# A change to a kernel

A Trainium2 kernel in raw Bass. Each change is traced through the code before it is run; then its result is given, and at the end why.

## The inputs

From the reference program:

~~~python
D_MODEL = 1024
BATCH = 1
SEQ = 1024
DEPTH = 2
GRID_W = 64
CTX_LEN = 256
N_HEADS = 8
N_KV_HEADS = 2
HEAD_DIM = 64
GROUP = N_HEADS // N_KV_HEADS
ATTN_W = N_HEADS * HEAD_DIM
KV_W = N_KV_HEADS * HEAD_DIM
SHORT_W = 512
SHORT_K = 3
CONF_W = 512
CONF_K = 31
N_BRANCH = 3
Q_BLOCK = 128
ROPE_THETA = 10000.0
RMS_EPS = 1e-6
LN_EPS = 1e-5
SPLIT_SIZES = (ATTN_W, KV_W, KV_W, ATTN_W,
               SHORT_W, SHORT_W, SHORT_W, SHORT_W,
               CONF_W, CONF_W, CONF_W,
               N_BRANCH * D_MODEL)
D_IN = sum(SPLIT_SIZES)
K_LO = ATTN_W
V_HI = ATTN_W + 2 * KV_W
kernel_name = "hybrid_gqa_shortconv_conformer_dit_block"
_drawn_inputs = setup_inputs
def setup_inputs(seed: int = 0) -> dict:
    key = jax.random.key(seed)
    ks = jax.random.split(key, 24)
    f32 = jnp.float32
    beta = (8.0 * DEPTH) ** -0.25
    def nrm(k, shape, scale):
        return jax.random.normal(k, shape, f32) * scale
    return {
        "x": nrm(ks[0], (BATCH, SEQ, D_MODEL), 1.0),
        "c": nrm(ks[1], (BATCH, D_MODEL), 1.0),
        "ctx": nrm(ks[2], (BATCH, CTX_LEN, D_MODEL), 1.0),
        "c_ctx": nrm(ks[3], (D_MODEL,), 1.0),
        "w_mod": nrm(ks[4], (DEPTH, D_MODEL, 3 * D_MODEL), D_MODEL ** -0.5),
        "b_mod": nrm(ks[5], (DEPTH, 3 * D_MODEL), 0.02),
        "w_in": nrm(ks[6], (DEPTH, D_MODEL, D_IN), D_MODEL ** -0.5),
        "q_gain": 1.0 + nrm(ks[7], (DEPTH, HEAD_DIM), 0.02),
        "k_gain": 1.0 + nrm(ks[8], (DEPTH, HEAD_DIM), 0.02),
        "w_proj_attn": nrm(ks[9], (DEPTH, ATTN_W, D_MODEL), beta * ATTN_W ** -0.5),
        "w_short_conv": nrm(ks[10], (DEPTH, SHORT_K, SHORT_W), SHORT_K ** -0.5),
        "w_proj_short": nrm(ks[11], (DEPTH, SHORT_W, D_MODEL), beta * SHORT_W ** -0.5),
        "w_conf_dw": nrm(ks[12], (DEPTH, CONF_K, CONF_W), CONF_K ** -0.5),
        "b_conf_dw": nrm(ks[13], (DEPTH, CONF_W), 0.02),
        "conf_ln_g": 1.0 + nrm(ks[14], (DEPTH, CONF_W), 0.02),
        "conf_ln_b": nrm(ks[15], (DEPTH, CONF_W), 0.02),
        "w_proj_conf": nrm(ks[16], (DEPTH, CONF_W, D_MODEL), beta * CONF_W ** -0.5),
        "b_proj_conf": nrm(ks[17], (DEPTH, D_MODEL), 0.02),
        "w_out": nrm(ks[18], (DEPTH, D_MODEL, D_MODEL), beta * D_MODEL ** -0.5),
        "post_ln_g": 1.0 + nrm(ks[19], (DEPTH, D_MODEL), 0.02),
        "post_ln_b": nrm(ks[20], (DEPTH, D_MODEL), 0.02),
    }
def setup_inputs(seed=0):
    import zlib
    import numpy as np
    out = dict(_drawn_inputs(seed))
    spreads = {}
    factors = {'ctx': 8.0,
     'c_ctx': 6.027,
     'b_mod': 6.147,
     'q_gain': 8.0,
     'k_gain': 8.0,
     'b_conf_dw': 8.0,
     'conf_ln_g': 58.661,
     'conf_ln_b': 53.441,
     'b_proj_conf': 35.364}
    for name, (base, spread) in spreads.items():
        noise = np.random.default_rng([zlib.crc32(name.encode()), seed]).standard_normal(out[name].shape)
        drawn = base * np.exp(spread * noise) if base else spread * noise
        out[name] = __import__('jax').numpy.asarray(drawn.astype(out[name].dtype))
    for name, factor in factors.items():
        out[name] = (out[name] * factor).astype(out[name].dtype)
    return out
~~~

## The kernel

This version passes the check below. Parts that the changes do not touch are left out, as marked.

~~~python
from contextlib import ExitStack
import numpy as np
import concourse.bass as bass
from concourse import mybir
F32 = mybir.dt.float32
F32R = mybir.dt.float32r
ACT = mybir.ActivationFunctionType
ALU = mybir.AluOpType
AX_X = mybir.AxisListType.X
P = 128
D = 1024
KD = D // P
LAT, CTX = 1024, 256
TALL = LAT + CTX
NTOK = TALL // P
DEPTH = 2
GRID_W = 64
HD = 64
NKV = 2
W3 = 512
KW = W3 // P
SHORT_K, CONF_K = 3, 31
SPAD, CPAD = SHORT_K // 2, CONF_K // 2
ALPHA = (2.0 * DEPTH) ** 0.25
# ... lines 25 to 28 left out
TL = [TALL] + [LAT] * (DEPTH - 1)
# ... lines 30 to 41 left out
I_QKV, I_G, I_ZA, I_CONF, I_SHORT, I_ZC, I_M, I_OUT, NJ = 0, 6, 30, 34, 42, 58, 62, 86, 102
N_PRE = 8
J0 = [0, NJ + N_PRE]
GRP = 512
V_PG, V_PB, V_BPC, V_CG, V_CB, V_BDW = 0, 8, 16, 24, 28, 32
V_WS = 36
V_WC = V_WS + KW * SHORT_K
V_BM = V_WC + KW * CONF_K
# ... lines 50 to 57 stand in the diff
PT0 = (1024, 3072)
S0 = 1536
O0 = 3584
TAPS = [t for t in range(CONF_K) if t != CPAD]
N_TAP = KW * len(TAPS)
TAPS_CONF, TAPS_SH, TAPS_SB = 12, 8, 10
def chunks(n):
    return [(c, min(512, n - c)) for c in range(0, n, 512)]
def segs(T):
# ... lines 67 to 79 stand in the diff
    return [(n + i, c, m) for i, (c, m) in enumerate(op_cols(l, op))]
def last_piece(l, op):
    return pieces(l, op)[-1][0]
def qkv_width(l, i):
    return TALL if i in (0, 5) else TL[l]
def wide(i):
    return W3 if I_M <= i < I_OUT else D
# ... lines 87 to 89 left out
def is_kept(n):
    l, i = tile_of(n)
    return l == DEPTH - 1 and i >= I_OUT + KD
# ... lines 93 to 97 left out
def gate_chunks(l):
    return [(g, c, m) for g in range(N_G) for c, m in chunks(TL[l]) if l == 0 or g < N_G - N_PRE or c >= GRP]
# ... lines 100 to 106 left out
def att_units(l):
    u = [(t, g, 0, NTOK) for t in range(LAT // P) for g in range(NKV)]
    if TL[l] > LAT:
# ... lines 110 to 153 left out
def fill_table(l):
# ... lines 155 to 160 left out
    for key, n in points:
        want += 512 * n
        first = at
# ... lines 164 to 176 left out
class Steps:
    def __init__(self, eng, sem):
        self.eng, self.sem, self.n = eng, sem, 0
    def done(self, ins):
        ins.then_inc(self.sem, 1)
        self.n += 1
        self.eng.wait_ge(self.sem, self.n)
def build(nc, hT_in, cvec, wmod, w8, w4, vecs, gains, rope, ident_in, outT):
    with ExitStack() as ctx:
# ... lines 186 to 200 left out
        HALF = KD * B5
        Uh = at("Uh", [P, KD, TALL], F32R, rU)
        Ul = at("Ul", [P, KD, TALL], F32R, rU + HALF)
        ACC = [at(f"ACC{l}", [P, KD, t], F32, rU) for l, t in enumerate(TL)]
        Mh = [at(f"Mh{l}", [P, KD, t], F32R, rU) for l, t in enumerate(TL)]
        YAh = [at(f"YAh{l}", [P, KW, t], F32R, rU + HALF) for l, t in enumerate(TL)]
        YAl = [at(f"YAl{l}", [P, KW, t], F32R, rU + HALF + KW * t * 4) for l, t in enumerate(TL)]
        Ml = [at(f"Ml{l}", [P, KD, t], F32R, rU + HALF) for l, t in enumerate(TL)]
# ... lines 209 to 219 left out
        stgP = [at(f"stgP{i}", [P, GRP], F32, rY + 4 * B5 + i * 2048) for i in range(N_PRE)]
        wmB = [at(f"wmB{i}", [P, D], F32, rY + i * 4096) for i in range(KD)]
        qo = at("qo", [P, NTOK, W3], F32, rX)
        cosT = [at("cosT0", [P, TALL], F32, rX), at("cosT1", [P, TALL], F32, rE + 2 * EW * 4)]
        sinT = [at("sinT0", [P, TALL], F32, rX + B5), at("sinT1", [P, TALL], F32, rE + 3 * EW * 4)]
        kT = at("kT", [P, NKV, TALL], F32R, rX + 20480)
        Vt = at("Vt", [P, NTOK, NKV, P], F32R, rX + 30720)
# ... lines 227 to 232 stand in the diff
        qd = [at(f"qd{i}", [P, 4, 2, HD], F32, rE + 4096 + i * 2048) for i in range(2)]
        qTh = [at(f"qTh{i}", [P, 512], F32R, rE + 8192 + i * 2048) for i in range(2)]
        qTl = [at(f"qTl{i}", [P, 512], F32R, rE + 12288 + i * 2048) for i in range(2)]
        ob = at("ob", [P, 512], F32, rE + 16384)
        PTh = [at(f"PTh{i}", [P, 512], F32R, rE + 18432 + i * 2048) for i in range(3)]
# ... lines 238 to 244 left out
        okh = [at(f"okh{i}", [P, D], F32R, o) for i, o in enumerate(keep)]
        okl = [at(f"okl{i}", [P, D], F32R, o + 4096) for i, o in enumerate(keep)]
        def split_of(n):
            l, i = tile_of(n)
            j = (i - I_OUT) % KD
            if l == DEPTH - 1 and i >= I_OUT and j < len(keep):
# ... lines 251 to 262 left out
        vec = small("vec", [P, DEPTH, NV])
# ... lines 264 to 266 left out
        mod = small("mod", [P, DEPTH, 3 * KD, 2])
# ... lines 268 to 277 left out
        hT1 = nc.dram_tensor("hT1", [KD, P, TALL], F32, kind="Internal").ap()
# ... lines 279 to 309 left out
        s_mean = sem("ln_mean")
# ... lines 311 to 356 left out
        s_csum = sem("ln_sum")
        s_dev = sem("ln_deviation")
        s_lsq = sem("ln_square")
        s_std = sem("ln_std")
        s_norm = sem("ln_normalised")
# ... lines 362 to 364 left out
        s_hst = sem("h_stored")
        s_outst = sem("out_stored")
# ... lines 367 to 375 left out
        def _(sp):
            def load(n):
# ... lines 378 to 385 left out
                if n >= 2:
                    sp.wait_ge(wsplit[n % 2], n // 2 * 2)
                sp.dma_start(wraw[n % 2][:, :w], src).then_inc(wland[n % 2], 16)
            sp.dma_start(craw[:], cvec).then_inc(s_c, 16)
            sp.dma_start(ident[:], ident_in).then_inc(s_c, 16)
            sp.dma_start(vec[:], vecs).then_inc(s_c, 16)
            for k in range(KD):
                sp.dma_start(wmA[k][:], wmod[0, k][:, :2 * D]).then_inc(s_wm[k], 16)
            load(0)
            for j in range(KD):
                sp.dma_start(hL[j][:], hT_in[j]).then_inc(s_hin[j], 16)
            load(1)
            sp.dma_start(cosT[0][:], rope[0]).then_inc(s_rope, 16)
            sp.dma_start(sinT[0][:], rope[1]).then_inc(s_rope, 16)
            sp.dma_start(gain[:], gains[0]).then_inc(s_gain, 16)
            for l in range(DEPTH):
                j0 = J0[l]
                T = TL[l]
                for i in range(2, I_CONF):
                    load(j0 + i)
                    if l > 0 and i == 2:
                        for t, d in enumerate((0, 1, 4, 5)):
                            sp.wait_ge(s_norm, 20 * l)
                            sp.dma_start(e[d][:, :TALL], tabs[t]).then_inc(s_tabl, 16)
                def load_mod(turn, ks):
                    a, part = ((0, 2), (1, 0), (1, 1), (1, 2))[turn]
                    if turn > 0:
                        sp.wait_ge(s_wmu, KD * (turn + 1))
                    for k in ks:
                        sp.dma_start(wmB[k][:], wmod[a, k][:, part * D:(part + 1) * D]).then_inc(s_wmb, 16)
                if l == 0:
                    wait_job(sp, I_ZA)
                for i in range(KW):
# ... lines 419 to 421 left out
                    sp.wait_ge(s_yaf, KW * l + i + 1)
                    sp.dma_start(yAd[i][:, :T], e[2 + i % 2][:, :T]).then_inc(s_yast[i % 2], 16)
                if l + 1 < DEPTH:
                    for p in range(2):
                        sp.wait_ge(s_yast[p], 8 * KW * (l + 1))
                    sp.wait_ge(s_tab, 4)
                    sp.dma_start(cosT[1][:], rope[0]).then_inc(s_rope, 16)
                    sp.dma_start(sinT[1][:], rope[1]).then_inc(s_rope, 16)
                    sp.dma_start(gain[:], gains[l + 1]).then_inc(s_gain, 16)
# ... lines 431 to 434 left out
                def load_gate(q):
                    if q < 2:
                        sp.wait_ge(s_yb, KW * (l + 1))
                    else:
                        sp.wait_ge(s_gp, N_G * l + q - 1)
                    sp.dma_start(e[2 + q % 2][:, :T], graw[q][:, :T]).then_inc(s_gl[q % 2], 16)
                def load_ya(i):
                    if i < 2:
                        sp.wait_ge(s_lacc, 20 * l + KW)
                        for p in range(2):
                            sp.wait_ge(s_yast[p], 8 * KW * (l + 1))
                    else:
                        sp.wait_ge(s_ya, KW * l + i - 1)
                    sp.dma_start(e[i % 2][:, :T], yAd[i][:, :T]).then_inc(s_yal[i % 2], 16)
# ... lines 449 to 456 left out
                        load_ya(0)
                        load_ya(1)
                    if q in (5, 6):
                        load_ya(q - 3)
# ... lines 461 to 468 stand in the diff
                        if j >= 2:
                            sp.wait_ge(s_z, KD * (2 * l + g) + j - 1)
                        elif g == 0:
                            sp.wait_ge(s_gp, N_G * (l + 1) - 1 + j)
                        sp.dma_start(e[2 + j % 2][:, c0:c0 + w], src[j][:, c0:c0 + w]).then_inc(s_hin[j], 16)
# ... lines 474 to 480 stand in the diff
                l, i = tile_of(n)
                w, par, nh = wide(i), n % 2, n // 2
                hi, lo = split_of(n)
                pool.wait_ge(wland[par], nh * 16 + 16)
                if l == DEPTH - 1 and i >= I_OUT:
                    wait_job(pool, J0[l] + (I_M if i < I_OUT + 2 else I_OUT) - 1)
# ... lines 487 to 491 left out
                for a in range(2):
# ... lines 493 to 495 left out
                    nc.gpsimd.tensor_tensor(lo[:, s], wraw[par][:, s],
                                            hi[:, s].bitcast(F32), ALU.subtract).then_inc(wsplit[par], 1)
            def table(turn, g, dst, tab):
                pool.wait_ge(s_rope, 32 * (turn + 1))
                pool.wait_ge(s_gain, 16 * (turn + 1))
                nc.gpsimd.tensor_tensor(
                    dst[:, :TALL].rearrange("p (t c) -> p t c", c=P),
                    tab[:].rearrange("p (t c) -> p t c", c=P),
                    gain[:, g:g + 1, :].broadcast_to([P, NTOK, P]), ALU.mult).then_inc(s_tab, 1)
# ... lines 505 to 511 left out
            for l in range(DEPTH):
                j0 = J0[l]
                T = TL[l]
# ... lines 515 to 584 left out
        def _(pe):
# ... lines 586 to 595 left out
            def job(n, T, hi, lo, before_k=None, c0=0):
                K = wide(tile_of(n)[1]) // P
                par = n % 2
                if jobs_of(n) > 1:
                    pe.wait_ge(sfree[par], jobs_of(n) - 1)
                for k in range(K):
                    if k % (K // 2) == 0 and not is_kept(n):
                        pe.wait_ge(wsplit[par], n // 2 * 2 + k // (K // 2) + 1)
                    if before_k is not None:
                        before_k(k)
                    ins = products(n, T, k, hi, lo, k == 0, k == K - 1, c0=c0)
                ins.then_inc(mm[par], 1)
# ... lines 608 to 640 left out
            def stat(l, op, src, which=(0, 1, 2)):
                for f, c, n in [p for i, p in enumerate(pieces(l, op)) if i in which]:
                    piece_wait(f)
                    mmul(tbank(f, n), ones[:], src[:, c:c + n], start=True, stop=True).then_inc(t_done, 1)
# ... lines 645 to 667 left out
            for l in range(DEPTH):
# ... lines 669 to 811 left out
                for i in range(I_ZA, I_CONF + 1):
                    job(j0 + i, T, Uh, Ul)
                for i in range(I_CONF + 1, I_ZC):
# ... lines 815 to 820 left out
                    job(j0 + i, T, Uh, Ul)
                job(j0 + I_ZC, T, Uh, Ul)
                job(j0 + I_ZC + 1, T, Uh, Ul)
                job(j0 + I_ZC + 2, T, Uh, Ul)
                if l == 0:
                    pe.wait_ge(s_mod, 5)
                def mean_inside(k):
                    if k in (2, 3, 5):
                        pe.wait_ge(s_csum, 6 * l + 1)
                        stat(l, O_CMEAN, e[4], ((2, 3, 5).index(k),))
                job(j0 + I_ZC + 3, T, Uh, Ul, mean_inside)
                def var_inside(k):
                    if k >= 1:
                        pe.wait_ge(s_csum, 6 * l + 2)
                        stat(l, O_CVAR, e[5], (k - 1,))
                for q in range(N_G):
                    before = None
                    if q == 0:
                        pe.wait_ge(s_yb, KW * (l + 1))
                    if q == 2:
                        before = var_inside
                    if q == 8:
                        before = lambda k: pe.wait_ge(s_ya, KW * l + k + 1)
# ... lines 844 to 869 stand in the diff
                    for i in range(N_PRE):
                        for r in range(24):
                            if (i, r) == (0, 12):
                                last_mean()
                            gate_matmul(J0[l + 1] - N_PRE + i, chunk_base(l + 1) - N_PRE + i, r, 0, GRP)
                        if i == 3:
                            pe.wait_ge(s_csum, 6 * l + 6)
# ... lines 877 to 886 stand in the diff
                    ins.then_inc(t_done, 1)
        @block.scalar
        def _(act):
            fn = nc.scalar.activation
            act.wait_ge(s_c, 48)
            act.wait_ge(s_ones, 4)
            fn(csilu[:, :, 0:2], craw[:], ACT.Silu).then_inc(s_csilu, 1)
            def u_high_float(l, j, src, dst, c0, w):
                for a, m, who in segs(TALL):
                    lo, hi = max(a, c0), min(a + m, c0 + w)
                    if lo < hi:
                        ins = fn(dst[:, lo:hi], src[:, lo - c0:hi - c0], ACT.Identity,
                                 scale=mod[:, l, KD + j, who:who + 1], bias=mod[:, l, j, who:who + 1])
                ins.then_inc(s_um[0], 1)
            act.wait_ge(s_mod, 1)
            for j in range(KD):
                if j % 2 == 0:
                    act.wait_ge(s_hin[j], 16)
                    u_high_float(0, j, hL[j], hL[j], 0, TALL)
                act.wait_ge(s_um[j % 2], j // 2 + 1)
                fn(Uh[:, j, :], hL[j][:], ACT.Copy).then_inc(s_ufp, 1)
            for l in range(DEPTH):
                j0 = J0[l]
                T = TL[l]
                xb = chunk_base(l)
                def evac(n):
# ... lines 913 to 916 left out
                    fn(fc[n % 2][:, :Tn], slot(n % 2, Tn), ACT.Copy).then_inc(sfree[n % 2], 1)
                    wait_slot(act, j0 + n)
                    act.sem_inc(s_fc, 1)
                def copy_pieces(op, dst, scale=1.0):
                    for f, c, n in pieces(l, op):
                        act.wait_ge(t_done, f + 1)
                        fn(dst[:, c:c + n], tbank(f, n), ACT.Copy, scale=scale).then_inc(t_free[f % 2], 1)
                    wait_piece(act, f)
                def square(op):
# ... lines 926 to 931 left out
                    fn(sq[:, :Tn], raw[i % 2][:, :Tn], ACT.Square).then_inc(s_sq, 1)
                def k_hi(g):
                    for f, c, n in pieces(l, O_KT0 + g):
                        act.wait_ge(t_done, f + 1)
                        fn(kT[:, g, c:c + n], tbank(f, n), ACT.Copy).then_inc(s_khi, 1)
# ... lines 937 to 941 left out
                def gate_out(key):
                    for chunk in done_chunks(l, key):
# ... lines 944 to 949 left out
                        fn(stg[x % 2][:, :m], PS[:, FB[x % 2]:FB[x % 2] + m], ACT.Copy).then_inc(f_free, 1)
# ... lines 951 to 957 left out
                if l > 0:
                    act.wait_ge(s_hst, 16 * 2 * KD)
# ... lines 960 to 972 left out
                def q_hi(un):
                    bank, n = PT[l, "q", un, 0]
                    act.wait_ge(pt_done[bank], n + 1)
                    fn(qTh[un % 2][:], PS[:, PT0[bank]:PT0[bank] + 512], ACT.Copy,
                       scale=HD ** -0.5).then_inc(pt_hi[bank], 1)
# ... lines 978 to 984 left out
                def o_copy(un):
                    act.wait_ge(s_pv, ub + un + 1)
                    fn(ob[HD:P], PS[HD:P, O0:O0 + 512], ACT.Copy).then_inc(s_oc, 1)
# ... lines 988 to 999 left out
                for step, (un, kt) in enumerate(steps_of(l)):
# ... lines 1001 to 1003 left out
                    fn(PTh[(sb + step) % 3][:], PS[:, PT0[bank]:PT0[bank] + 512], ACT.Copy).then_inc(pt_hi[bank], 1)
# ... lines 1005 to 1024 left out
                for i in range(KW):
# ... lines 1026 to 1028 left out
                    fn(e[4 + i % 2][:, :T], slot(i % 2, T), ACT.Silu).then_inc(sfree[i % 2], 1)
# ... lines 1030 to 1034 left out
                for i in range(KW):
# ... lines 1036 to 1038 left out
                    fn(e[0][:, :T], slot(0, T), ACT.Sigmoid).then_inc(sfree[0], 1)
# ... lines 1040 to 1045 left out
                for i in range(KW):
# ... lines 1047 to 1049 left out
                    fn(e[0][:, :T], slot(0, T), ACT.Copy).then_inc(sfree[0], 1)
# ... lines 1051 to 1053 left out
                    fn(e[4][:, :T], slot(0, T), ACT.Silu).then_inc(sfree[0], 1)
                    act.wait_ge(s_ybf, KW * l + i + 1)
                    fn(Yh[:, i, :T], e[3][:, :T], ACT.Copy).then_inc(s_ybh, 1)
                def silu_z(i):
# ... lines 1058 to 1060 left out
                    fn(hc[:, i, :T], slot(i % 2, T), ACT.Silu).then_inc(sfree[i % 2], 1)
                def squares(first, srcs):
                    for n, s in enumerate(srcs):
                        act.wait_ge(s_dev, first + n + 1)
                        if n >= 2:
                            act.wait_ge(s_lacc, first + n - 1)
                        fn(e[n % 2][:, :T], s, ACT.Square).then_inc(s_lsq, 1)
                def mean(op, nt):
                    copy_pieces(op, e[4], float(KD) / nt)
                    act.sem_inc(s_mean, 1)
                def root(op, nt):
                    for f, c, n in pieces(l, op):
                        act.wait_ge(t_done, f + 1)
                        fn(e[4][:, c:c + n], tbank(f, n), ACT.Sqrt, scale=float(KD) / nt,
                           bias=eps[:]).then_inc(t_free[f % 2], 1)
                    wait_piece(act, f)
                    act.sem_inc(s_std, 1)
# ... lines 1078 to 1083 left out
                def attn_hi(i):
                    act.wait_ge(s_yal[i % 2], 16 * (2 * l + i // 2 + 1))
                    fn(YAh[l][:, i, :T], e[i % 2][:, :T], ACT.Copy).then_inc(s_yah, 1)
                def conf_act(i):
                    act.wait_ge(s_norm, 20 * l + i + 1)
                    fn(cv[:, i, :T], cv[:, i, :T], ACT.Silu, scale=vec[:, l, V_CG + i:V_CG + i + 1],
                       bias=vec[:, l, V_CB + i:V_CB + i + 1]).then_inc(s_hact, 1)
                def conf_hi(i):
                    wait_job(act, j0 + I_M + 7)
                    act.wait_ge(s_ycf, KW * l + i + 1)
                    fn(Yh[:, i, :T], cv[:, i, :T], ACT.Copy).then_inc(s_ych, 1)
                def merged_hi(j):
                    act.wait_ge(s_mgf, KD * l + j + 1)
                    fn(Mh[l][:, j, :T], e[4 + j % 2][:, :T], ACT.Copy).then_inc(s_mgh, 1)
                wait_job(act, j0 + I_ZC + 3)
                for q in range(N_G):
                    act.wait_ge(s_gl[q % 2], 16 * (N_G // 2 * l + q // 2 + 1))
                    fn(e[2 + q % 2][:, :T], e[2 + q % 2][:, :T], ACT.Sigmoid).then_inc(s_sg, 1)
                    if q == 2:
                        root(O_CVAR, KW)
# ... lines 1104 to 1115 left out
                nxt = l + 1 < DEPTH
                if l == 0:
                    act.wait_ge(s_mod, 5)
                def scaled(g, j):
                    n = j0 + I_OUT + g * KD + j
                    c0, w = group(l, g)
                    wait_job(act, n)
                    if j >= 2:
                        act.wait_ge(s_z, KD * (2 * l + g) + j - 1)
                    for a, m, who in segs(T):
                        lo, hi = max(a, c0), min(a + m, c0 + w)
                        if lo < hi:
                            ins = fn(e[j % 2][:, lo:hi], PS[:, SLOT[n % 2] + lo - c0:SLOT[n % 2] + hi - c0], ACT.Copy,
                                     scale=mod[:, l, 2 * KD + j, who:who + 1])
                    ins.then_inc(sfree[n % 2], 1)
                def group_squares(g, js):
                    c0, w = group(l, g)
                    first = 20 * l + KW + KD * g
                    for j in js:
# ... lines 1135 to 1160 stand in the diff
                def early_gate(i):
                    x = chunk_base(l + 1) - N_PRE + i
                    act.wait_ge(f_done, x + 1)
                    fn(stgP[i][:], PS[:, FB[x % 2]:FB[x % 2] + GRP], ACT.Copy).then_inc(f_free, 1)
                    act.wait_ge(f_free, x + 1)
                    act.dma_start(graw[N_G - N_PRE + i][:, :GRP], stgP[i][:]).then_inc(s_pst, 16)
                for j in range(KD):
                    scaled(0, j)
                mean(O_OMEAN[0], KD)
                group_squares(0, range(4))
                scaled(1, 0)
                group_squares(0, range(4, KD))
                scaled(1, 1)
                if nxt:
                    root(O_OVAR[0], KD)
                    scaled(1, 2)
                    next_u(0, 0)
                    next_u(0, 1)
                    scaled(1, 3)
                    next_u(0, 2)
                    next_u(0, 3)
                    for j in range(4, KD):
                        scaled(1, j)
                    mean(O_OMEAN[1], KD)
                    group_squares(1, range(2))
                    early_gate(0)
                    group_squares(1, range(2, 5))
                    early_gate(1)
                    group_squares(1, range(5, KD))
                    early_gate(2)
                    root(O_OVAR[1], KD)
# ... lines 1192 to 1194 left out
                    early_gate(5)
                    next_u(1, 1)
                    early_gate(6)
                    early_gate(7)
                    next_u(1, 2)
# ... lines 1200 to 1225 stand in the diff
            tt, stt, ts = nc.vector.tensor_tensor, nc.vector.scalar_tensor_tensor, nc.vector.tensor_scalar
            def mod_row(row, bank, turn):
                dve.wait_ge(s_wmu, KD * turn)
                nc.vector.tensor_copy(row[:], PS[:, bank:bank + 512]).then_inc(s_modrow, 1)
            def bias_of(l, part, n):
                return vec[:, l, V_BM + KD * part:V_BM + KD * part + 4 * n].rearrange(
                    "p (q m w) -> p q m w", m=4, w=1).broadcast_to([P, n, 4, 2])
            def mod_col(turn):
# ... lines 1234 to 1237 left out
                st.done(tt(x, cols[:, 0, :, :, 0:2], bias_of(l, part, 2), ALU.add))
                ins = tt(x, cols[:, 1, :, :, 0:2], x, ALU.add)
                if part == 1:
                    st.done(ins)
                    x = mod[:, l, KD:2 * KD]
                    ins = ts(x, x, 1.0, None, ALU.add)
# ... lines 1244 to 1247 left out
            st.done(tt(mod[:, 0, 0:2 * KD].rearrange("p (q m) w -> p q m w", m=4), cols[:, :, :, 0:2],
                       bias_of(0, 0, 4), ALU.add))
            ts(mod[:, 0, KD:2 * KD], mod[:, 0, KD:2 * KD], 1.0, None, ALU.add).then_inc(s_mod, 1)
            def u_low_float(l, j, src, dst, c0, w):
                for a, m, who in segs(TALL):
                    lo, hi = max(a, c0), min(a + m, c0 + w)
                    if lo < hi:
                        ins = ts(dst[:, lo:hi], src[:, lo - c0:hi - c0], mod[:, l, KD + j, who:who + 1],
                                 mod[:, l, j, who:who + 1], ALU.mult, ALU.add)
                ins.then_inc(s_um[1], 1)
            dve.wait_ge(s_mod, 1)
            for j in range(KD):
                if j % 2 == 0:
                    dve.wait_ge(s_hin[j + 1], 16)
                    u_low_float(0, j + 1, hL[j + 1], hL[j + 1], 0, TALL)
                dve.wait_ge(s_ufp, j + 1)
                tt(Ul[:, j, :], hL[j][:], Uh[:, j, :].bitcast(F32), ALU.subtract).then_inc(s_u, 1)
            for l in range(DEPTH):
                j0 = J0[l]
                T = TL[l]
                def mean_square(n, Tn):
                    H2 = 2 * Tn // P
                    dve.wait_ge(s_sq, 5 * l + n + 1)
                    st.done(nc.vector.reduce_sum(ss[:, :H2], sq[:, :Tn].rearrange("p (h d) -> p h d", d=HD), AX_X))
                    ts(ms[:, n % 2, :H2], ss[:, :H2], 1.0 / HD, RMS_EPS, ALU.mult, ALU.add).then_inc(s_ms, 1)
                def normed(n, Tn, A, B, dst):
                    H2 = 2 * Tn // P
                    dve.wait_ge(s_rstd, 5 * l + n + 1)
                    tt(qn[:, :Tn].rearrange("p (h d) -> p h d", d=HD),
                       raw[n % 2][:, :Tn].rearrange("p (h d) -> p h d", d=HD),
                       rstd[:, n % 2, :H2].rearrange("p (h o) -> p h o", o=1).broadcast_to([P, H2, HD]),
                       ALU.mult).then_inc(s_rawfree, 1)
# ... lines 1280 to 1296 left out
                def q_out(i):
                    def f(Tn):
                        tt(qo[:, :Tn // P, i * P:(i + 1) * P], qa[:, :Tn].rearrange("p (t c) -> p t c", c=P),
                           qb[:, :Tn].rearrange("p (t c) -> p t c", c=P), ALU.add).then_inc(s_q, 1)
                    return f
                def k_lo(g):
                    for i, (f, c, n) in enumerate(pieces(l, O_KT0 + g)):
                        dve.wait_ge(s_khi, 6 * l + 3 * g + i + 1)
                        tt(kT[HD:P, g, c:c + n], tbank(f, n)[HD:P], kT[HD:P, g, c:c + n].bitcast(F32),
                           ALU.subtract).then_inc(t_free[f % 2], 1)
                    wait_piece(dve, f)
                    dve.sem_inc(s_kv, 1)
                def v_lo(which):
                    for i in which:
                        f, c, n = pieces(l, O_V)[i]
                        dve.wait_ge(s_vhi, 3 * l + i + 1)
                        tt(Vt[:, c // P:(c + n) // P, :, HD:P].rearrange("p t g d -> p (t g) d"),
                           tbank(f, n).rearrange("p (h d) -> p h d", d=HD),
                           Vt[:, c // P:(c + n) // P, :, 0:HD].rearrange("p t g d -> p (t g) d").bitcast(F32),
                           ALU.subtract).then_inc(t_free[f % 2], 1)
# ... lines 1317 to 1322 left out
                if l > 0:
                    dve.wait_ge(s_hst, 16 * 2 * KD)
# ... lines 1325 to 1334 left out
                def q_lo(un):
                    bank, n = PT[l, "q", un, 0]
                    dve.wait_ge(pt_hi[bank], n + 1)
                    stt(qTl[un % 2][:], PS[:, PT0[bank]:PT0[bank] + 512], HD ** -0.5, qTh[un % 2][:].bitcast(F32),
                        ALU.mult, ALU.subtract).then_inc(pt_free[bank], 1)
# ... lines 1340 to 1345 left out
                def norm(un, h):
# ... lines 1347 to 1352 left out
                    ts(p, p, r, None, ALU.mult).then_inc(s_pn, 1)
# ... lines 1354 to 1371 left out
                for step, (un, kt) in enumerate(steps_of(l)):
# ... lines 1373 to 1376 left out
                    tt(PTl[b][:], PS[:, PT0[bank]:PT0[bank] + 512], PTh[b][:].bitcast(F32),
                       ALU.subtract).then_inc(pt_free[bank], 1)
# ... lines 1379 to 1392 left out
                for i in range(KW):
# ... lines 1394 to 1396 left out
                    tt(e[2 + i % 2][:, :T].rearrange("p (t c) -> p t c", c=P), qo[:, :T // P, i * P:(i + 1) * P],
                       e[4 + i % 2][:, :T].rearrange("p (t c) -> p t c", c=P), ALU.mult).then_inc(s_yaf, 1)
# ... lines 1399 to 1412 left out
                dve.wait_ge(s_pad, sum(len(segs(t)) + 1 for t in TL[:l + 1]))
# ... lines 1414 to 1436 left out
                for i in range(KW):
# ... lines 1438 to 1459 left out
                    tt(e[3][:, :T], e[2][:, :T], e[4][:, :T], ALU.mult).then_inc(s_ybf, 1)
                    conv_taps(TAPS_SB)
                    dve.wait_ge(s_ybh, KW * l + i + 1)
                    tt(Yl[:, i, :T], e[3][:, :T], Yh[:, i, :T].bitcast(F32), ALU.subtract).then_inc(s_yb, 1)
                def inverse_std(k, c0, w):
                    dve.wait_ge(s_std, k + 1)
                    st.done(nc.vector.reciprocal(e[4][:, c0:c0 + w], e[4][:, c0:c0 + w]))
                def add_square(j, first, c0, w):
                    dve.wait_ge(s_lsq, first + j + 1)
                    total, x = e[5][:, c0:c0 + w], e[j % 2][:, c0:c0 + w]
                    if j == 0:
                        nc.vector.tensor_copy(total, x).then_inc(s_lacc, 1)
                    else:
                        dve.wait_ge(s_lacc, first + j)
                        tt(total, total, x, ALU.add).then_inc(s_lacc, 1)
# ... lines 1475 to 1477 left out
                dve.sem_inc(s_csum, 1)
                dve.wait_ge(s_mean, 3 * l + 1)
                for i in range(KW):
                    tt(cv[:, i, :T], cv[:, i, :T], e[4][:, :T], ALU.subtract).then_inc(s_dev, 1)
# ... lines 1482 to 1485 left out
                dve.sem_inc(s_csum, 1)
                def conf_norm(i):
                    tt(cv[:, i, :T], cv[:, i, :T], e[4][:, :T], ALU.mult).then_inc(s_norm, 1)
                def conf_out(i):
                    dve.wait_ge(s_hact, KW * l + i + 1)
                    wait_slot(dve, j0 + I_ZC + i)
                    tt(cv[:, i, :T], cv[:, i, :T], hc[:, i, :T], ALU.mult).then_inc(s_ycf, 1)
                def attn_lo(i):
                    dve.wait_ge(s_yah, KW * l + i + 1)
                    tt(YAl[l][:, i, :T], e[i % 2][:, :T], YAh[l][:, i, :T].bitcast(F32), ALU.subtract).then_inc(s_ya, 1)
                def conf_lo(i):
                    dve.wait_ge(s_ych, KW * l + i + 1)
                    tt(Yl[:, i, :T], cv[:, i, :T], Yh[:, i, :T].bitcast(F32), ALU.subtract).then_inc(s_yc, 1)
                def merged_lo(j):
                    dve.wait_ge(s_mgh, KD * l + j + 1)
                    tt(Ml[l][:, j, :T], e[4 + j % 2][:, :T], Mh[l][:, j, :T].bitcast(F32), ALU.subtract).then_inc(s_mg, 1)
                for q in range(N_G):
# ... lines 1503 to 1506 left out
                    if q == KD:
                        dve.wait_ge(s_norm, 20 * l + KW)
                    y, gate, tmp = slot(n % 2, T), e[2 + q % 2][:, :T], e[4 + q % 2][:, :T]
                    if branch == 0:
                        tt(ACC[l][:, j, :T], y, gate, ALU.mult).then_inc(sfree[n % 2], 1)
                    elif branch == 1:
                        tt(tmp, y, gate, ALU.mult).then_inc(sfree[n % 2], 1)
                    else:
                        if j >= 2:
                            dve.wait_ge(s_mg, KD * l + j - 1)
                        stt(tmp, y, vec[:, l, V_BPC + j:V_BPC + j + 1], gate, ALU.add, ALU.mult).then_inc(sfree[n % 2], 1)
                    wait_slot(dve, n)
                    dve.sem_inc(s_gp, 1)
                    if branch == 1:
                        st.done(tt(ACC[l][:, j, :T], ACC[l][:, j, :T], tmp, ALU.add))
                    elif branch == 2:
                        tt(tmp, ACC[l][:, j, :T], tmp, ALU.add).then_inc(s_mgf, 1)
                    if q == 2:
                        inverse_std(3 * l, 0, T)
# ... lines 1526 to 1537 left out
                        merged_lo(q - 17)
                merged_lo(KD - 1)
                nxt = l + 1 < DEPTH
                def z_sum(g, j):
                    c0, w = group(l, g)
# ... lines 1543 to 1563 stand in the diff
                        add_square(j, first, c0, w)
                        dve.wait_ge(s_lacc, first + KD)
                        dve.sem_inc(s_csum, 1)
# ... lines 1567 to 1579 stand in the diff
                           ALU.subtract).then_inc(s_u, 1)
                for j in range(KD):
                    z_sum(0, j)
                dve.wait_ge(s_mean, 3 * l + 2)
                deviations(0, range(4))
                z_sum(1, 0)
                deviations(0, range(4, KD))
                z_sum(1, 1)
                if nxt:
                    inverse_std(3 * l + 1, *group(l, 0))
                    normalised(0, range(4))
                    z_sum(1, 2)
                    next_u(0, 0)
                    next_u(0, 1)
                    normalised(0, range(4, KD))
                    z_sum(1, 3)
                    next_u(0, 2)
# ... lines 1597 to 1628 stand in the diff
def _cols(v):
    return v.reshape(-1, P).T
def _rope():
    q = HD // 4
    freqs = (10000.0 ** (-np.arange(q, dtype=np.float32) / q)).astype(np.float32)
# ... lines 1634 to 1642 left out
def kernel(**inputs):
# ... lines 1644 to 1647 left out
    for l in range(DEPTH):
# ... lines 1649 to 1663 left out
    feed = {
        "hT_in": hT,
        "cvec": np.stack([_cols(a["c"][0]), _cols(a["c_ctx"])], 2),
        "wmod": a["w_mod"].reshape(DEPTH, KD, P, 3 * D),
# ... lines 1668 to 1677 left out
    args.append(nc.dram_tensor("outT", (KD, P, LAT), F32, kind="ExternalOutput").ap())
# ... lines 1679 to 1681 left out
~~~

## The check

Each version is built for the chip and then run in the instruction-level simulator with its race detector on. The run must end, and the outputs must be finite and agree with the reference within bounds. A version can fail by a data race, a semaphore race, a deadlock, NaN or inf, wrong values, a read of memory that it has not written, or a refusal by the build. The simulator fills memory that was never written with NaN and refuses most reads of bytes that still belong to an earlier tile. The race detector takes semaphore waits and drains, with what follows from them, as order. Queue order serves between TensorE's matmuls and transposes, except in the row-tile case below; on another engine it does not order a compute instruction's write after an earlier compute instruction's read, whatever the distance. It also counts as data races, when nothing orders them, two engines on one PSUM bank and 32-partition quadrant, reads included; two matmuls from different row tiles of one tiling mode into one bank and quadrant; and two Pool instructions in which different Q7 cores both read or both write the same 16 partitions, the cores being counted from each operand's start partition. A wait on an engine's compute instruction covers its earlier compute instructions. Most reads of SBUF or PSUM bytes last written under another tensor's name are refused, padding included.

## Change 1, to the kernel above

~~~diff
--- before.py
+++ after.py
@@ -50,8 +50,8 @@
 NV = V_BM + 3 * KD
 O_K, O_Q0, O_KT0, O_KT1, O_Q1, O_Q2, O_Q3, O_V = range(8)
 QKV_OPS = (O_K, O_Q0, O_Q1, O_Q2, O_Q3, O_V)
-O_CMEAN, O_CVAR, N_OPS = 8, 9, 14
-O_OMEAN, O_OVAR = (10, 12), (11, 13)
+O_CMEAN, O_CVAR, N_OPS = 8, 9, 16
+O_OMEAN, O_OVAR = (10, 12, 14), (11, 13, 15)
 SLOT = (0, 1536)
 TB = (3072, 3584)
 FB = (0, 512)
@@ -67,13 +67,15 @@
     return [(0, LAT, 0)] + ([(LAT, CTX, 1)] if T > LAT else [])
 def op_width(l, op):
     return TALL if l == 0 or op in (O_K, O_V, O_KT0, O_KT1) else LAT
+def groups(l):
+    rest = [(GRP, TL[l] - GRP)] if l + 1 < DEPTH else [(GRP, 256), (GRP + 256, 256)]
+    return [(0, GRP)] + rest
 def group(l, g):
-    return (0, GRP) if g == 0 else (GRP, TL[l] - GRP)
+    return groups(l)[g]
 def op_cols(l, op):
-    for g in range(2):
+    for g in range(3):
         if op in (O_OMEAN[g], O_OVAR[g]):
-            c0, w = group(l, g)
-            return [(c0 + c, m) for c, m in chunks(w)]
+            return [(c0 + c, m) for c0, w in groups(l)[g:g + 1] for c, m in chunks(w)]
     return chunks(op_width(l, op))
 def pieces(l, op):
     n = sum(len(op_cols(a, b)) for a in range(DEPTH) for b in range(N_OPS) if (a, b) < (l, op))
@@ -227,6 +229,9 @@
         hc = at("hc", [P, KW, HCW], F32, rX)
         cv = at("cv", [P, KW, TALL], F32, rX + 21248)
         Z = [at("Z0", [P, KD, GRP], F32, rX), at("Z1", [P, KD, TALL - GRP], F32, rX + KD * GRP * 4)]
+        def zt(l, g, j):
+            c0, w = group(l, g)
+            return Z[0][:, j, :w] if g == 0 else Z[1][:, j, c0 - GRP:c0 - GRP + w]
         e = [at(f"e{i}", [P, EW], F32, rE + i * EW * 4) for i in range(6)]
         kd = at("kd", [P, NTOK, NKV, 2, HD], F32, rE + 2 * EW * 4)
         stg = [at(f"stg{i}", [P, 512], F32, rE + i * 2048) for i in range(2)]
@@ -461,8 +466,7 @@
                 src = hT_in if l == 0 else hT1
                 if l > 0:
                     sp.wait_ge(s_hst, 16 * 2 * KD)
-                for g in range(2):
-                    c0, w = group(l, g)
+                for g, (c0, w) in enumerate(groups(l)):
                     for j in range(KD):
                         if not is_kept(j0 + I_OUT + g * KD + j):
                             load(j0 + I_OUT + g * KD + j)
@@ -474,7 +478,7 @@
                 if l + 1 < DEPTH:
                     for n in range(j0 + NJ, J0[l + 1] + 2):
                         load(n)
-            sp.wait_ge(s_outst, 16 * 2 * KD)
+            sp.wait_ge(s_outst, 16 * 3 * KD)
         @block.gpsimd
         def _(pool):
             def split(n):
@@ -844,26 +848,25 @@
                     if q == 16:
                         before = lambda k: pe.wait_ge(s_yc, KW * l + k + 1)
                     job(j0 + I_M + q, T, *((YAh[l], YAl[l]) if q // 8 == 1 else (Yh, Yl)), before)
-                def sums_inside(mean_job, var_job, j):
+                def sums_inside(places, g, j):
                     def hook(k):
-                        if (j, k) == mean_job:
-                            pe.wait_ge(s_csum, 6 * l + 3)
-                            stat(l, O_OMEAN[0], e[4])
-                        if (j, k) == var_job:
-                            pe.wait_ge(s_csum, 6 * l + 4)
-                            stat(l, O_OVAR[0], e[5])
+                        for x, var in places.get((g, j, k), ()):
+                            pe.wait_ge(s_csum, 6 * l + 3 + 2 * x + var)
+                            stat(l, (O_OVAR if var else O_OMEAN)[x], e[4 + var])
                     return hook
                 nxt = l + 1 < DEPTH
                 c0, w = group(l, 0)
                 job(j0 + I_OUT, w, Mh[l], Ml[l], lambda k: pe.wait_ge(s_mg, KD * l + k + 1))
                 for j in range(1, KD):
                     job(j0 + I_OUT + j, w, Mh[l], Ml[l])
-                c0, w = group(l, 1)
-                for j in range(KD):
-                    job(j0 + I_OUT + KD + j, w, Mh[l], Ml[l], sums_inside((0, 3), (2, 1) if nxt else (3, 1), j), c0)
+                places = {(1, 0, 3): [(0, 0)], (1, 2, 1): [(0, 1)]} if nxt else {
+                    (1, 1, 2): [(0, 0)], (1, 7, 4): [(0, 1)], (2, 1, 4): [(1, 0)], (2, 7, 4): [(1, 1)]}
+                for g, (c0, w) in list(enumerate(groups(l)))[1:]:
+                    for j in range(KD):
+                        job(j0 + I_OUT + g * KD + j, w, Mh[l], Ml[l], sums_inside(places, g, j), c0)
                 def last_mean():
-                    pe.wait_ge(s_csum, 6 * l + 5)
-                    stat(l, O_OMEAN[1], e[4])
+                    pe.wait_ge(s_csum, 6 * l + 3 + 2 * g)
+                    stat(l, O_OMEAN[g], e[4])
                 if nxt:
                     wait_slot(pe, j0 + NJ - 2)
                     pe.wait_ge(s_u, 2 * KD)
@@ -877,10 +880,10 @@
                             stat(l, O_OVAR[1], e[5])
                 else:
                     last_mean()
-                    (f, c, n), = pieces(l, O_OVAR[1])
+                    (f, c, n), = pieces(l, O_OVAR[g])
                     piece_wait(f)
                     for j in range(KD):
-                        pe.wait_ge(s_lsq, 20 * l + KW + KD + j + 1)
+                        pe.wait_ge(s_lsq, 20 * l + KW + KD * g + j + 1)
                         ins = mmul(tbank(f, n), ones[:], e[j % 4][:, c:c + n], start=(j == 0), stop=(j == KD - 1))
                         if j < KD - 4:
                             ins.then_inc(s_lacc, 1)
@@ -1135,26 +1138,26 @@
                         act.wait_ge(s_dev, first + j + 1)
                         if j >= 2:
                             act.wait_ge(s_lacc, first + j - 1)
-                        fn(e[j % 2][:, c0:c0 + w], Z[g][:, j, :w], ACT.Square).then_inc(s_lsq, 1)
+                        fn(e[j % 2][:, c0:c0 + w], zt(l, g, j), ACT.Square).then_inc(s_lsq, 1)
                 def new_h(g, js):
                     c0, w = group(l, g)
                     done = KD * (2 * l + g)
                     for j in js:
                         act.wait_ge(s_norm, 20 * l + KW + KD * g + j + 1)
-                        fn(Z[g][:, j, :w], Z[g][:, j, :w], ACT.Identity, scale=vec[:, l, V_PG + j:V_PG + j + 1],
+                        fn(zt(l, g, j), zt(l, g, j), ACT.Identity, scale=vec[:, l, V_PG + j:V_PG + j + 1],
                            bias=vec[:, l, V_PB + j:V_PB + j + 1]).then_inc(s_hn, 1)
                     for j in js:
                         act.wait_ge(s_hn, done + j + 1)
                         if nxt:
-                            act.dma_start(hT1[j][:, c0:c0 + w], Z[g][:, j, :w]).then_inc(s_hst, 16)
+                            act.dma_start(hT1[j][:, c0:c0 + w], zt(l, g, j)).then_inc(s_hst, 16)
                         else:
-                            act.dma_start(outT[j][:, c0:c0 + w], Z[g][:, j, :w]).then_inc(s_outst, 16)
+                            act.dma_start(outT[j][:, c0:c0 + w], zt(l, g, j)).then_inc(s_outst, 16)
                 def next_u(g, p):
                     c0, w = group(l, g)
                     new_h(g, (2 * p, 2 * p + 1))
                     if p > 0:
                         act.wait_ge(s_u, KD * (1 + g) + 2 * p - 1)
-                    u_high_float(l + 1, 2 * p, Z[g][:, 2 * p, :], e[2], c0, w)
+                    u_high_float(l + 1, 2 * p, zt(l, g, 2 * p), e[2], c0, w)
                     for j in (2 * p, 2 * p + 1):
                         act.wait_ge(s_um[j % 2], KD // 2 * (1 + g) + p + 1)
                         fn(Uh[:, j, c0:c0 + w], e[2 + j % 2][:, c0:c0 + w], ACT.Copy).then_inc(s_ufp, 1)
@@ -1200,26 +1203,36 @@
                     next_u(1, 3)
                     act.wait_ge(s_pst, 16 * N_PRE)
                 else:
-                    scaled(1, 2)
+                    for j in range(2, 6):
+                        scaled(1, j)
                     root(O_OVAR[0], KD)
-                    scaled(1, 3)
-                    scaled(1, 4)
+                    scaled(1, 6)
+                    scaled(1, 7)
+                    mean(O_OMEAN[1], KD)
+                    group_squares(1, range(4))
+                    scaled(2, 0)
+                    scaled(2, 1)
                     new_h(0, range(4))
-                    scaled(1, 5)
+                    group_squares(1, range(4, KD))
+                    for j in range(2, 6):
+                        scaled(2, j)
                     new_h(0, range(4, KD))
-                    for j in range(6, KD):
-                        scaled(1, j)
-                    mean(O_OMEAN[1], KD)
-                    c0, w = group(l, 1)
-                    first = 20 * l + KW + KD
+                    root(O_OVAR[1], KD)
+                    scaled(2, 6)
+                    scaled(2, 7)
+                    new_h(1, range(4))
+                    mean(O_OMEAN[2], KD)
+                    c0, w = group(l, 2)
+                    first = 20 * l + KW + 2 * KD
                     for j in range(KD):
                         act.wait_ge(s_dev, first + j + 1)
                         if j >= 4:
                             act.wait_ge(s_lacc, first + j - 3)
-                        fn(e[j % 4][:, c0:c0 + w], Z[1][:, j, :w], ACT.Square).then_inc(s_lsq, 1)
-                    root(O_OVAR[1], KD)
-                    new_h(1, range(0, 4))
+                        fn(e[j % 4][:, c0:c0 + w], zt(l, 2, j), ACT.Square).then_inc(s_lsq, 1)
                     new_h(1, range(4, KD))
+                    root(O_OVAR[2], KD)
+                    new_h(2, range(0, 4))
+                    new_h(2, range(4, KD))
         @block.vector
         def _(dve):
             st = Steps(dve, c_dve)
@@ -1543,21 +1556,21 @@
                     done = KD * (2 * l + g)
                     wait_slot(dve, j0 + I_OUT + g * KD + j)
                     dve.wait_ge(s_hin[j], 16 * (2 * l + g + 2))
-                    stt(Z[g][:, j, :w], e[2 + j % 2][:, c0:c0 + w], ALPHA, e[j % 2][:, c0:c0 + w], ALU.mult,
+                    stt(zt(l, g, j), e[2 + j % 2][:, c0:c0 + w], ALPHA, e[j % 2][:, c0:c0 + w], ALU.mult,
                         ALU.add).then_inc(s_z, 1)
                     dve.wait_ge(s_z, done + j + 1)
                     total = e[4][:, c0:c0 + w]
                     if j == 1:
-                        st.done(tt(total, Z[g][:, 0, :w], Z[g][:, 1, :w], ALU.add))
+                        st.done(tt(total, zt(l, g, 0), zt(l, g, 1), ALU.add))
                     elif j > 1:
-                        st.done(tt(total, total, Z[g][:, j, :w], ALU.add))
+                        st.done(tt(total, total, zt(l, g, j), ALU.add))
                     if j == KD - 1:
                         dve.sem_inc(s_csum, 1)
                 def deviations(g, js):
                     c0, w = group(l, g)
                     first = 20 * l + KW + KD * g
                     for j in js:
-                        tt(Z[g][:, j, :w], Z[g][:, j, :w], e[4][:, c0:c0 + w], ALU.subtract).then_inc(s_dev, 1)
+                        tt(zt(l, g, j), zt(l, g, j), e[4][:, c0:c0 + w], ALU.subtract).then_inc(s_dev, 1)
                         if j >= 1:
                             add_square(j - 1, first, c0, w)
                     if j == KD - 1:
@@ -1567,13 +1580,13 @@
                 def normalised(g, js):
                     c0, w = group(l, g)
                     for j in js:
-                        tt(Z[g][:, j, :w], Z[g][:, j, :w], e[4][:, c0:c0 + w], ALU.mult).then_inc(s_norm, 1)
+                        tt(zt(l, g, j), zt(l, g, j), e[4][:, c0:c0 + w], ALU.mult).then_inc(s_norm, 1)
                 def next_u(g, p):
                     c0, w = group(l, g)
                     dve.wait_ge(s_hn, KD * (2 * l + g) + 2 * p + 2)
                     if p > 0:
                         dve.wait_ge(s_u, KD * (1 + g) + 2 * p)
-                    u_low_float(l + 1, 2 * p + 1, Z[g][:, 2 * p + 1, :], e[3], c0, w)
+                    u_low_float(l + 1, 2 * p + 1, zt(l, g, 2 * p + 1), e[3], c0, w)
                     for j in (2 * p, 2 * p + 1):
                         dve.wait_ge(s_ufp, KD * (1 + g) + j + 1)
                         tt(Ul[:, j, c0:c0 + w], e[2 + j % 2][:, c0:c0 + w], Uh[:, j, c0:c0 + w].bitcast(F32),
@@ -1597,32 +1610,43 @@
                     next_u(0, 3)
                     for j in range(4, KD):
                         z_sum(1, j)
-                else:
-                    z_sum(1, 2)
-                    inverse_std(3 * l + 1, *group(l, 0))
-                    z_sum(1, 3)
-                    normalised(0, range(4))
-                    z_sum(1, 4)
-                    normalised(0, range(4, KD))
-                    for j in range(5, KD):
-                        z_sum(1, j)
-                dve.wait_ge(s_mean, 3 * l + 3)
-                if nxt:
+                    dve.wait_ge(s_mean, 3 * l + 3)
                     deviations(1, range(KD))
-                else:
-                    c0, w = group(l, 1)
-                    for j in range(KD):
-                        tt(Z[1][:, j, :w], Z[1][:, j, :w], e[4][:, c0:c0 + w], ALU.subtract).then_inc(s_dev, 1)
-                    dve.wait_ge(s_dev, 20 * l + KW + 2 * KD)
-                inverse_std(3 * l + 2, *group(l, 1))
-                if nxt:
+                    inverse_std(3 * l + 2, *group(l, 1))
                     normalised(1, range(2))
                     for p in range(4):
                         if p < 3:
                             normalised(1, (2 * p + 2, 2 * p + 3))
                         next_u(1, p)
                 else:
-                    normalised(1, range(KD))
+                    for j in range(2, 6):
+                        z_sum(1, j)
+                    inverse_std(3 * l + 1, *group(l, 0))
+                    z_sum(1, 6)
+                    z_sum(1, 7)
+                    normalised(0, range(4))
+                    dve.wait_ge(s_mean, 3 * l + 3)
+                    deviations(1, range(4))
+                    z_sum(2, 0)
+                    z_sum(2, 1)
+                    deviations(1, range(4, KD))
+                    z_sum(2, 2)
+                    z_sum(2, 3)
+                    normalised(0, range(4, KD))
+                    z_sum(2, 4)
+                    z_sum(2, 5)
+                    inverse_std(3 * l + 2, *group(l, 1))
+                    z_sum(2, 6)
+                    z_sum(2, 7)
+                    normalised(1, range(4))
+                    dve.wait_ge(s_mean, 3 * l + 4)
+                    c0, w = group(l, 2)
+                    for j in range(KD):
+                        tt(zt(l, 2, j), zt(l, 2, j), e[4][:, c0:c0 + w], ALU.subtract).then_inc(s_dev, 1)
+                    normalised(1, range(4, KD))
+                    dve.wait_ge(s_dev, 20 * l + KW + 3 * KD)
+                    inverse_std(3 * l + 3, *group(l, 2))
+                    normalised(2, range(KD))
 def _tiles(w):
     K, N = w.shape
     return np.ascontiguousarray(w.reshape(K // P, P, N // P, P).transpose(2, 1, 0, 3)).reshape(N // P, P, K)
~~~

### Trace

1. The hunks in order.
- Constants: `N_OPS` 14 to 16; `O_OMEAN`/`O_OVAR` gain 14 and 15.
- `groups`: layer 1 becomes (0,512), (512,256), (768,256); layer 0 keeps (0,512), (512,768). `op_cols` follows it.
- `zt` views `Z[0]`/`Z[1]` by group.
- SP: `e[2]`/`e[3]` loads over three groups, `s_hin`; the closing `s_outst` wait becomes 16*3*KD.
- PE: `places` puts the sums inside jobs; a third job group; `last_mean` and the last variance use `g`; `s_csum`, `s_lsq`, `s_lacc`, TB banks.
- ACT: `zt` replaces `Z[g]`; new layer-1 order; `s_std`, `s_mean`, `s_hn`, `s_outst`.
- DVE: the same, with `s_dev`, `s_norm`, `s_lacc`, `e[5]`.

2. Piece numbers. Does the larger `N_OPS` shift `f` in layer 0? For l=0, `groups(l)[2:3]` is empty, so ops 14 and 15 add no piece and layer 1 starts at the old number. In layer 1 ops 10 to 15 have one piece each (512, 512, 256, 256, 256, 256), in the order mean0, var0, mean1, var1, mean2, var2. PE emits them at (1,1,2), (1,7,4), (2,1,4), (2,7,4), then after the jobs: the same order. ACT consumes mean0, root0, mean1, root1, mean2, root2. Bank parity agrees.

3. Job numbers. `j0 + I_OUT + g * KD + j` for g=2 is 110+86+16+j = 212 to 219, with i 102 to 109, past NJ. Is anything shown broken by that? `wide(i)` gives D; `is_kept` is true for i >= 94, so SP loads nothing and `job` skips `wsplit`; `split_of` uses `(i - I_OUT) % KD`, so j 0 to 6 select the `okh`/`okl` tiles again, and j 7, past `len(keep)`, takes `wh[1]`/`wl[1]` as in group 0. Parity of n equals j%2, matching `e[j % 2]` and the slots. The bodies of `tile_of` and `jobs_of` and the addresses of `keep` are left out; nothing printed shows them rejecting these numbers.

4. `Z` bounds. `zt(1,1,j)` is columns 0:256 of `Z[1]`, `zt(1,2,j)` 256:512 out of 768; layer 0 group 1 is 0:768. `u_high_float` and `u_low_float` slice `lo - c0` to `hi - c0`, at most w. Each part is written under the same name by `stt` before it is read. Closed.

5. SP loads. `s_hin[j]` is awaited at `16 * (2 * l + g + 2)`: 64, 80, 96 in layer 1, after 48 from layer 0. For g=2, j=0 and 1 have no wait of their own; could they overwrite live data? They write `e[2]`/`e[3]` at 768:1024, which groups 0 and 1 never touch, and SP earlier passed `s_gp` 47 and 48, freeing whole gate rows. Could the increment to 96 meet the wait for 80? SP has by then passed `s_z` 24+6=30, after `z_sum(1,0)` and `(1,1)`. For j=7 the wait is 32+6=38. Closed.

6. Counters. At the start of layer 1 `s_dev`, `s_lsq`, `s_lacc` and `s_norm` stand at 20. Conformer adds 4, group 0 makes 32, group 1 makes 40, group 2 makes 48 (`s_lacc` 44). `first` for group 2 is 40. The DVE waits for `s_dev` 48. `s_csum` from 6: 9, 10, 11, 12, 13 for mean0, var0, mean1, var1, mean2, equal to `6 * l + 3 + 2 * x + var` and `last_mean` with g=2. `s_mean` 5, 6, 7 and `s_std` 5, 6, 7 match 3l+2 to 3l+4. `g` in `last_mean` is the loop's last value, 1 in layer 0 (6l+5 as before) and 2 in layer 1.

7. Does `s_lacc` now have two incrementers that can mix? DVE brings it to 40 in `deviations(1, ...)`, which waits for `first + KD` = 40. Only then does DVE raise `s_dev` to 41, which ACT awaits before the square that PE awaits before its first `s_lacc` increment. ACT's wait for 41 at j=4 can only be met by PE. Ordered.

8. Deadlock, first stretch. PE stops in job (1,1) at k=2 for `s_csum` 9, raised by `z_sum(0,7)`, which needs only group-0 jobs. ACT: mean0, four squares, `scaled(1,0)` from a finished job, four squares, `scaled(1,1)`. DVE interleaves identically. ACT then runs `scaled(1,2..5)`, freeing slots so that job (1,7) starts; its k=4 wait for `s_csum` 10 is already met, so root0 is fed. `scaled(1,6)` and `(1,7)` wait for `z_sum(1,4)` and `(1,5)`, which DVE runs before `inverse_std`.

9. Middle and last. `z_sum(1,7)` raises `s_csum` to 11; job (2,1), needing the slot of (1,7), stops at k=4 for it, so mean1 arrives. Squares of group 1 0..3 pair with `deviations(1, range(4))`; then `scaled(2,0)`, `(2,1)` serve `z_sum`. `new_h(0, range(4))` needs `s_norm` 28, issued by DVE before deviations. `scaled(2,4)` waits for `z_sum(2,2)`, issued before `normalised(0,4..7)`; no circle. Root1 needs job (2,7), whose slot is freed by `scaled(2,5)` before it. `new_h(1, range(4))` needs `normalised(1, range(4))`, which needs root1 only. mean2 needs `z_sum(2,7)`, issued earlier. All waits point backwards.

10. Reuse of `e`. Group 1 squares write `e[0]`/`e[1]` at 512:768 after `s_dev` 33, behind all `z_sum(1, ...)` reads. The new `e[5]` writes at 512:768 are column-disjoint from PE's read at 0:512; `s_lacc` orders each addition, and the Trainium skill warns that same-engine order alone is not visibility. Earlier `e[5]` readers are behind `s_mg` and the output jobs. Root1 overwrites `e[4]` 512:768 only after var1, hence after `s_csum` 12 and the last deviation. Final squares use `e[0..3]` at 768:1024 after every `z_sum(2, ...)`; rewrites at j>=4 wait for PE's `s_lacc`.

11. In-place `Z`. Could `normalised(2, ...)` overtake ACT's square reads? `inverse_std` awaits `s_std` 7, behind PE's eight matmuls, behind all squares. `normalised(1,4..7)` was preceded by group 1's `s_lsq` waits. Output DMAs follow `s_hn`, 32 to 40 for group 2, and no later write touches `Z`. The stores are 24, matching 384.

12. PSUM. Sums sit in banks 6 and 7 and jobs in 0 to 5; the Trainium skill states that two engines on one bank and quadrant collide. `piece_wait` on the piece two earlier is met: mean2 needs mean1 copied, var2 needs root1, both earlier in ACT's order and independent of PE's later work.

13. No fault follows from the printed lines. The riskiest new access is the group-2 job sequence with squares over `e[0..3]`, closed by `act.wait_ge(s_lacc, first + j - 3)` and the `s_dev` wait; the remaining doubt is the unprinted `tile_of` and `jobs_of` at numbers past 211. The forecast is a pass.

Verdict before the run: it passes the check (chance of passing: 86 in 100).

### Result

The version passed the check. It also gave the right result on a Trainium2 chip.

## Why change 1 passed

A near version deadlocked:

~~~text
DeadlockException: Deadlock detected!
simulate(): machine quiescent with 42 timeline(s) still parked — deadlock:
  core 0 I-17664: parked on SemWait { wait: SyncWait { sync_type: semaphore, id: 124, ant_name: Some("slot_free0"), wait_mode: sem_ge_imm, wait_value: Some(77), wait_reg: None }, receive_overhead_ns: 29 }
  core 0 I-17
~~~

From that version to this one (the hunks that bear on the fault; 2 others are left out):

~~~diff
--- before.py
+++ after.py
@@ -861,5 +861,5 @@
                     job(j0 + I_OUT + j, w, Mh[l], Ml[l])
                 places = {(1, 0, 3): [(0, 0)], (1, 2, 1): [(0, 1)]} if nxt else {
-                    (1, 1, 2): [(0, 0)], (2, 0, 4): [(0, 1)], (2, 1, 4): [(1, 0)], (2, 6, 4): [(1, 1)]}
+                    (1, 1, 2): [(0, 0)], (1, 7, 4): [(0, 1)], (2, 1, 4): [(1, 0)], (2, 7, 4): [(1, 1)]}
                 for g, (c0, w) in list(enumerate(groups(l)))[1:]:
                     for j in range(KD):
@@ -1204,20 +1204,18 @@
                     act.wait_ge(s_pst, 16 * N_PRE)
                 else:
-                    for j in range(2, 4):
+                    for j in range(2, 6):
                         scaled(1, j)
                     root(O_OVAR[0], KD)
-                    for j in range(4, 6):
-                        scaled(1, j)
-                    new_h(0, range(4))
-                    for j in range(6, KD):
-                        scaled(1, j)
-                    new_h(0, range(4, KD))
+                    scaled(1, 6)
+                    scaled(1, 7)
                     mean(O_OMEAN[1], KD)
                     group_squares(1, range(4))
                     scaled(2, 0)
                     scaled(2, 1)
+                    new_h(0, range(4))
                     group_squares(1, range(4, KD))
                     for j in range(2, 6):
                         scaled(2, j)
+                    new_h(0, range(4, KD))
                     root(O_OVAR[1], KD)
                     scaled(2, 6)
~~~

The easiest place to break was layer 1's first variance. `root(O_OVAR[0], KD)` needs the sum that PE issues inside a job, and `job` opens with `pe.wait_ge(sfree[par], jobs_of(n) - 1)`. So ACT must evacuate the job two earlier before it reaches `root`. Here the sum sits at `(1, 7, 4)`; that job needs `scaled(1, 5)`, and `for j in range(2, 6)` runs it before `root`.

The near version put the sum at `(2, 0, 4)`, but ACT ran group 1's evacuations only up to `scaled(1, 3)` before `root`. PE could run jobs (1,4) and (1,5); job (1,6) needed `scaled(1, 4)`, which stood behind `root`.

The message fits: `slot_free0` parked at 77. With each layer's 24 gate tiles and the eight tiles 102 to 109 outside the slots, even jobs before (1,6) are 39 in layer 0 and 38 in layer 1, together 77. `jobs_of` is not printed and the message names no engine: the line may be PE's at job (1,6), or DVE's at `wait_slot` in `z_sum(1, 4)`, since neither that helper's body nor the near version's DVE order is printed. Either way the evacuation that is missing is `scaled(1, 4)`. The rule is in the code: the slots of the output jobs are freed in ACT's program order.

Both edits are needed: `(2, 0, 4)` requires `scaled(1, 6)`, which still follows `root` (not run).

The trace in hindsight. The forecast was right. Steps 8 and 9 decided it: `scaled(1,2..5)` frees the slot of job (1,7) before root0, and `scaled(2,5)` that of job (2,7) before root1. One clause of step 9 is too narrow: `normalised(1, range(4))` does not need root1 only, because DVE runs `z_sum(2, 6)` and `z_sum(2, 7)` before it, and they need `scaled(2, 6)` and `scaled(2, 7)`. ACT runs both before `new_h(1, range(4))`, so the conclusion stands. Recounted and holding: jobs 212 to 219, `s_csum` 9 to 13, `s_lacc` 44, `s_z` 30 and 38, `s_hn` 40, stores 24 for 384. Step 3 rested on the unprinted `tile_of`, `jobs_of` and `keep`; step 12 on the body of `piece_wait`. The pass settles both doubts for the simulator, and the chip run gave the right result.

To carry over. When a reduction is moved inside a later matmul job and its consumer is moved on the evacuating engine, list the slot waits before that job and check that every evacuation they need precedes the consumer in that engine's program order.
